# A change to a kernel

A Trainium2 kernel in raw Bass. Each change is traced through the code before it is run; then its result is given, and at the end why.

## The inputs

From the reference program:

~~~python
D_MODEL = 1024
BATCH = 1
SEQ = 512
DEPTH = 2
GRID_W = 64
CTX_LEN = 256
N_MOD = 6
LN_EPS = 1e-6
DEEPNORM_ALPHA = (2 * DEPTH) ** 0.25
DEEPNORM_BETA = (8 * DEPTH) ** -0.25
MLA_HEADS = 8
MLA_Q_RANK = 384
MLA_KV_RANK = 256
MLA_NOPE = 64
MLA_ROPE = 32
MLA_V = 64
MLA_SCALE = (MLA_NOPE + MLA_ROPE) ** -0.5
ROPE_BASE = 10000.0
ATTN_BLOCK = 128
GLA_HEADS = 4
GLA_DK = 64
GLA_DV = 128
GLA_GATE_RANK = 16
GLA_TAU = 16.0
GLA_CHUNK = 64
EV_WIDTHS = (MLA_Q_RANK, MLA_KV_RANK, MLA_ROPE,
             GLA_HEADS * GLA_DK, GLA_HEADS * GLA_DK, GLA_HEADS * GLA_DV, GLA_HEADS * GLA_DV,
             GLA_GATE_RANK, GLA_GATE_RANK)
EV_SPLITS = tuple(sum(EV_WIDTHS[:i + 1]) for i in range(len(EV_WIDTHS) - 1))
EV_IN = sum(EV_WIDTHS)
MIX_OUT = MLA_HEADS * MLA_V + GLA_HEADS * GLA_DV
RG_WIDTH = 1280
RG_BLOCKS = 10
RG_BW = RG_WIDTH // RG_BLOCKS
RG_CONV = 4
RG_CONV_LEFT = 2
RG_C = 8.0
PEER_HEADS = 8
PEER_NK = 128
PEER_N = PEER_NK * PEER_NK
PEER_TOPK = 16
~~~

The reference program's inputs, by name, type and shape:

~~~text
x: float32 [1, 512, 1024]
c: float32 [1, 1024]
ctx: float32 [1, 256, 1024]
c_ctx: float32 [1024]
mod_w: float32 [2, 1024, 6144]
mod_b: float32 [2, 6144]
ln_g: float32 [2, 2, 1024]
ln_b: float32 [2, 2, 1024]
ev_w_in: float32 [1, 1024, 2240]
ev_q_norm: float32 [1, 384]
ev_kv_norm: float32 [1, 256]
ev_w_uq: float32 [1, 384, 768]
ev_w_ukv: float32 [1, 256, 1024]
ev_gla_wa2: float32 [1, 2, 16, 256]
ev_gla_ba: float32 [1, 2, 256]
ev_gla_norm: float32 [1, 512]
ev_w_out: float32 [1, 1024, 1024]
od_w_in: float32 [1, 1024, 2560]
od_conv_w: float32 [1, 4, 1280]
od_conv_b: float32 [1, 1280]
od_gate_w: float32 [1, 2, 2, 10, 128, 128]
od_gate_b: float32 [1, 2, 2, 1280]
od_lambda: float32 [1, 2, 1280]
od_w_out: float32 [1, 1280, 1024]
peer_wq: float32 [2, 1024, 2048]
peer_k1: float32 [2, 128, 128]
peer_k2: float32 [2, 128, 128]
peer_u: float32 [2, 16384, 1024]
peer_v: float32 [2, 16384, 1024]
~~~

## The kernel

This version passes the check below. Parts that the changes do not touch are left out, as marked.

~~~python
from contextlib import ExitStack, contextmanager
from itertools import count
import itertools
import numpy as np
import concourse.bass as bass
from concourse import mybir
F32 = mybir.dt.float32
F16 = mybir.dt.float16
I32 = mybir.dt.int32
U32 = mybir.dt.uint32
ALU = mybir.AluOpType
ACT = mybir.ActivationFunctionType
# ... lines 13 to 34 left out
PCH = 128
# ... lines 36 to 810 left out
def project_and_norm(nc, io, mods, H, src, w_name, tiles, layer, which, tag, after=None, out=None, later=None, early={}):
# ... lines 812 to 817 left out
    with ExitStack() as c:
# ... lines 819 to 839 left out
        with signals(nc, "mvec_in", "shifting", "modulated", "turned", "high_done", "low_done", "vec_in", "prod", "read", "var_done", "rooted", "eps_set", "normed", "own", "stored",
# ... lines 841 to 845 left out
            with nc.Block() as block:
# ... lines 847 to 898 left out
                    for i in range(n + 3):
                        if w_name and i < n:
                            product(i)
                        if later and i < 2:
                            vector_product(i, 0)
                            vector_product(i, 1)
                        if after and i >= 3:
                            turn(i - 3)
                        if later and 3 <= i < 3 + 2 * (count - 2):
                            vector_product(2 + (i - 3) // 2, (i - 3) % 2)
                @block.scalar
                def _(act):
                    def high(i):
                        act.wait_ge(turned, i + 1)
                        nc.scalar.activation(hh[:, :, i * P:i * P + P], pt[i % 2][:, :, :], ACT.Copy).then_inc(high_done, 1)
                    act.wait_ge(eps_set, 1)
                    for i in range(n + 3):
                        if i < n:
                            act.wait_ge(var_done, i + 1)
                            nc.scalar.activation(mv[:, i % YB, 2:3], mv[:, i % YB, 1:2], ACT.Sqrt, bias=eps[:, :]).then_inc(rooted, 1)
                        if after and i >= 3:
                            high(i - 3)
                @block.vector
                def _(dve):
                    step = InOrder(dve, own)
                    nc.vector.memset(eps[:, :], EPS).then_inc(eps_set, 1)
                    dve.wait_ge(vec_in, 64)
                    def gather(i):
                        t, yi = tiles[i], y[i % YB]
                        if i >= YB:
                            dve.wait_ge(normed, i - YB + 1)
                        if w_name:
                            dve.wait_ge(prod, i + 1)
                            f = ps[i % 2][:, :]
                        else:
                            f = src[:, t, :]
                        nc.vector.tensor_tensor(yi[:, :], f, vec[1 if t < CTX_TILES else 0][:, :], ALU.mult).then_inc(read, 1)
                        dve.wait_ge(read, i + 1)
                        step(nc.vector.scalar_tensor_tensor(yi[:, :], H[:, t, :], ALPHA, yi[:, :], ALU.mult, ALU.add))
                        for h in range(2):
                            step.mark(nc.vector.bn_stats(stats[:, i % YB, h, :], yi[:, h * 512:h * 512 + 512]))
                        step.wait()
                        nc.vector.bn_aggr(mv[:, i % YB, 0:2], stats[:, i % YB, :, :].rearrange("p h s -> p (h s)")).then_inc(var_done, 1)
                    def scale(i):
                        dve.wait_ge(rooted, i + 1)
                        nc.vector.reciprocal(mv[:, i % YB, 3:4], mv[:, i % YB, 2:3])
                        step(nc.vector.scalar_tensor_tensor(y[i % YB][:, :], y[i % YB][:, :], mv[:, i % YB, 0:1], vec[2][:, :],
                                                            ALU.subtract, ALU.mult))
                        nc.vector.scalar_tensor_tensor(H[:, tiles[i], :], y[i % YB][:, :], mv[:, i % YB, 3:4], vec[3][:, :],
                                                       ALU.mult, ALU.add).then_inc(normed, 1)
                    def modulate(i):
                        t = tiles[i]
                        v = 1 if t < CTX_TILES else 0
                        dve.wait_ge(normed, i + 1)
                        if i == 0:
                            dve.wait_ge(mvec_in, 64)
                        if i >= 2:
                            dve.wait_ge(turned, i - 1)
                        nc.vector.scalar_tensor_tensor(rows_of(i)[:, :], mvec[:, 2 * v + 1, :], 1.0, H[:, t, :],
                                                       ALU.add, ALU.mult).then_inc(shifting, 1)
                        dve.wait_ge(shifting, i + 1)
                        nc.vector.tensor_tensor(rows_of(i)[:, :], rows_of(i)[:, :], mvec[:, 2 * v, :], ALU.add).then_inc(modulated, 1)
                    def low(i):
                        dve.wait_ge(high_done, i + 1)
                        nc.vector.tensor_tensor(hl[:, :, i * P:i * P + P], pt[i % 2][:, :, :], hh[:, :, i * P:i * P + P],
                                                ALU.subtract).then_inc(low_done, 1)
                    def vector_sum(x):
                        dve.wait_ge(mbias_in, 16)
                        dve.wait_ge(mprod, 2 * x + 2)
                        piece = mrows[:, x * D:x * D + D]
                        nc.vector.tensor_tensor(piece, piece, ps[x % 2][0:2, :], ALU.add).then_inc(madded, 1)
                    for i in range(n + 3):
                        if i < n:
                            gather(i)
                        if 1 <= i <= n:
                            scale(i - 1)
                        if after and 2 <= i <= n + 1:
                            modulate(i - 2)
                        if after and i >= 3:
                            low(i - 3)
# ... lines 979 to 985 stand in the diff
        self.ur, self.uh, self.ul, self.u_in, self.u_cut, self.u_split, self.first_cut = ur, uh, ul, u_in, u_cut, u_split, first_cut
        self.low_by = low_by
        self.cut = [16 if x == "dma" else 1 for x in low_by]
        self.split = [2 if x == "dma" else 1 for x in low_by]
        self.split_upto = list(itertools.accumulate(self.split))
@contextmanager
def table_ring(nc, layer):
    with ExitStack() as c:
        ring = lambda n, d: [c.enter_context(nc.sbuf_tensor(f"ca_{n}{b}{layer}", [P, KD, P], d)) for b in range(RING)]
        ur, uh, ul = ring("ur", F32), ring("uh", F16), ring("ul", F16)
        u_in0, u_in1, u_in2, u_in3, u_cut0, u_cut1, u_cut2, u_cut3, u_split, first_cut = c.enter_context(
            signals(nc, "u_in0", "u_in1", "u_in2", "u_in3", "u_cut0", "u_cut1", "u_cut2", "u_cut3", "u_split", "first_cut"))
        yield Ring(ur, uh, ul, (u_in0, u_in1, u_in2, u_in3), (u_cut0, u_cut1, u_cut2, u_cut3), u_split, first_cut,
                   LOW_BY[layer])
def peer_scores(nc, io, hh, hl, scores, layer, first_tile, ring):
    N = 2 * PH
    c0 = first_tile * P
    spans = [(a, min(512, TOK - c0 - a)) for a in range(0, TOK - c0, 512)]
    nt = TILES - first_tile
    with ExitStack() as c:
        w = [c.enter_context(nc.sbuf_tensor(f"sc_w{j}{layer}", [P, KD, P], F32)) for j in range(2)]
        wh = [c.enter_context(nc.sbuf_tensor(f"sc_wh{j}{layer}", [P, KD, P], F16)) for j in range(2)]
        wl = [c.enter_context(nc.sbuf_tensor(f"sc_wl{j}{layer}", [P, KD, P], F16)) for j in range(2)]
        zero = c.enter_context(nc.sbuf_tensor(f"sc_zero{layer}", [P, KD], F32))
        keys = c.enter_context(nc.sbuf_tensor(f"sc_keys{layer}", [P, 2, P], F32))
        qT = [c.enter_context(nc.sbuf_tensor(f"sc_qT{j}{layer}", [P, TOK], F32)) for j in range(2)]
        so = [c.enter_context(nc.sbuf_tensor(f"sc_so{j}{layer}", [P, nt, P], F32)) for j in range(2)]
        Q = [c.enter_context(nc.psum_tensor(f"sc_Q{j}{layer}", [P, 1024], F32)) for j in range(2)]
        S = [c.enter_context(nc.psum_tensor(f"sc_S{j}{layer}", [P, 8, P], F32)) for j in range(2)]
        with signals(nc, "keys_in", "w_in0", "w_in1", "q_prod", "q_copied", "s_prod", "s_copied", "stored0", "stored1",
                     "w_cut", "pown", "w_high") as (keys_in, w_in0, w_in1, q_prod, q_copied, s_prod, s_copied, stored0, stored1, w_cut, pown, w_high):
            w_in, stored = (w_in0, w_in1), (stored0, stored1)
            src = io["peer_wq"][layer]
            with nc.Block() as block:
                @block.sync
                def _(sp):
                    sp.dma_start(keys[:, :, :], io["peer_keys"][layer]).then_inc(keys_in, 16)
                    with sp.Fori(0, N // 2) as it:
                        for j in range(2):
                            sp.wait_ge(w_cut, it * 2 + (j + 1))
                            sp.dma_start(w[j][:, :, :], src[bass.ds(it * 2 + j, 1)].rearrange("o p (k m) -> p (o k) m", k=KD)).then_inc(w_in[j], 16)
                    for j in range(RING):
                        sp.dma_start(ring.ur[j][:, :, :], io["peer_u"][layer][j].rearrange("p (k n) -> p k n", k=KD)).then_inc(ring.u_in[j], 16)
                @block.gpsimd
                def _(pool):
                    step = InOrder(pool, pown)
                    step(nc.gpsimd.memset(zero[:, :], 0.0))
                    zeros = zero[:, :].unsqueeze(2).broadcast_to([P, KD, P])
                    pool.sem_inc(w_cut, 2)
                    pool.wait_ge(w_cut, 4)
                    with pool.Fori(1, N // 2) as it:
                        step.base, step.n = it * 2 - 1, 0
                        for j in range(2):
                            pool.wait_ge(w_in[j], it * 16 + 16)
                            pool.wait_ge(q_prod, it * 2 + (j + 1))
                            step(nc.gpsimd.tensor_tensor(wh[j][:, :, :], w[j][:, :, :], zeros, ALU.add))
                            nc.gpsimd.tensor_tensor(wl[j][:, :, :], w[j][:, :, :], wh[j][:, :, :], ALU.subtract).then_inc(w_cut, 1)
                @block.tensor
                def _(pe):
                    pe.sem_inc(q_prod, 2)
                    pe.wait_ge(keys_in, 16)
                    with pe.Fori(0, N // 2) as it:
                        for j in range(2):
                            pe.wait_ge(w_cut, it * 2 + (j + 3))
                            pe.wait_ge(q_copied, it * 2 + (j + 1))
                            for a, n in spans:
                                for k in range(KD):
                                    for x, (lhs, rhs) in enumerate(three_products(wh, wl, hh, hl)):
                                        last = nc.tensor.matmul(Q[j][:, a:a + n], lhs[j][:, k, :], rhs[:, k, a:a + n],
                                                                start=(k == 0 and x == 0), stop=(k == KD - 1 and x == 2))
                            last.then_inc(q_prod, 1)
                        for j in range(2):
                            pe.wait_ge(q_copied, it * 2 + (j + 3))
                            pe.wait_ge(s_copied, it * 2 + (j + 1))
                            for t in range(nt):
                                last = nc.tensor.matmul(S[j][:, t, :], qT[j][:, t * P:t * P + P], keys[:, j, :], start=True, stop=True)
                            last.then_inc(s_prod, 1)
                @block.scalar
                def _(act):
                    dst = scores.rearrange("t p (h k) -> p t h k", h=N)
# ... lines 1066 to 1107 left out
PRE = (12, 16)
def choose_and_activate(nc, io, ident, hh, hl, scores, gates, acts, chosen_rows, chosen_gates, layer, first_tile, kept, u_rows, dots, ring):
    c0 = first_tile * P
    NG = GATHERED[layer]
    HS = kept[0]
    NT = TOK - c0 - NG * P
# ... lines 1114 to 1118 left out
    E = STEPS // TURNS
    ahead, beside, midway_at = {4: (12, 16, 7), 3: (17, 19, 10)}[nt]
    ur, uh, ul, u_in, u_cut, u_split, low_by = ring.ur, ring.uh, ring.ul, ring.u_in, ring.u_cut, ring.u_split, ring.low_by
    first_cut, cut, split_upto = ring.first_cut, ring.cut, ring.split_upto
    CT = ahead + beside
    tail = PCH - CT * nt
    PARTS = 4
    pre = PRE[layer]
    tail -= pre
    SLOTS = NG * PH * PTOP
    by_step, BY_HEAD = {1: ([2] * STEPS, 2), 2: ([2, 3] * (STEPS // 2), 4)}[NG]
    upto_step = list(itertools.accumulate(by_step, initial=0))
    BY_STEPS = upto_step[STEPS]
    UG = 4
    BY_TILE = BY_STEPS + BY_HEAD * PH
    assert tail >= 0 and CT % RING == 0 and pre % RING == 0
    assert nt * BY_TILE - BY_HEAD * PH == SLOTS
    def chunk_of_dot(x):
        n, r = divmod(x, BY_TILE)
        if r < BY_STEPS:
            step = max(e for e in range(STEPS) if upto_step[e] <= r)
            return pre + ahead + n * CT + beside * (step + 1) // STEPS
        return pre + (n + 1) * CT + ahead // 2 + ahead * (r - BY_STEPS) // (2 * BY_HEAD * PH)
    low_at = lambda x: max(0, (2 * STEPS * x - 2 * STEPS + beside) // (2 * beside))
    with ExitStack() as c:
        sb = lambda n, s, d=F32: c.enter_context(nc.sbuf_tensor(f"ca_{n}{layer}", s, d))
        ga = [sb(f"ga{b}", [P, NT]) for b in range(2)]
        s = sb("s", [P, 2 * PH, P])
        top = sb("top", [P, PH, 2, PTOP])
        ti = sb("ti", [P, PH, 2, PTOP], U32)
        cand = sb("cand", [P, PH, CAND])
        ids = sb("ids", [P, 2, PH, PTOP], F16)
        best = sb("best", [P, 2, PH, 8])
        pos = sb("pos", [P, 2, PH, 8], U32)
        shifted_pos = sb("shifted_pos", [P, 2, PH * PTOP], U32)
        row_f = sb("row_f", [P, PH * PTOP])
        col_f = sb("col_f", [P, 4, PH * PTOP])
        places2 = sb("places2", [P, 2, 2, PH * 8, 2], F16)
        picked = sb("picked", [P, 2 * PH * 8 * PTOP], F16)
        ex = sb("ex", [P, 2, PH, 8])
        sm = sb("sm", [P, PH, 2])
        tick = sb("tick", [1, 1])
        sel = sb("sel", [P, 3, PH * PTOP])
        iota = sb("iota", [P, P], F16)
        cols = sb("cols", [P, 4, P], F16)
        iota32 = sb("iota32", [P, P])
        iota2 = sb("iota2", [P, P, 2], F16)
        unused = [x[:, a:a + B // 2, (TOK - 2 * P):TOK].rearrange("p a (n b) -> p a n b", b=2) for x in (hh, hl) for a in (0, B // 2)]
        equal = unused[0:2]
        hot = [[sb(f"hot{j}{part}", [P, B // 2, P, 2], F16) for part in range(2)] + [unused[2 + j]] for j in range(2)]
        stage = sb("stage", [P, P, P])
        ug = [sb(f"ug{x}", [P, D]) for x in range(UG - 1)] + [HS]
        A = [c.enter_context(nc.psum_tensor(f"ca_A{b}{layer}", [P, 512], F32)) for b in range(2)]
        hp = c.enter_context(nc.psum_tensor(f"ca_hp{layer}", [P, D], F32))
        G = [c.enter_context(nc.psum_tensor(f"ca_G{j}{layer}", [P, B, P], F32)) for j in range(2)]
        T = G[0][:, 0:3, :]
        names = ("act_stored0", "act_stored1", "issuing", "first_done", "gelu_done", "iota_in", "score_in", "s_read",
                 "shifted", "exped", "chosen", "turned", "cols_done", "hot_done", "prod", "read", "gate_stored",
                 "own", "gown", "pown", "rows_ready", "dotted") + tuple(f"ug_in{x}" for x in range(UG))
        with signals(nc, *names) as (
                act_stored0, act_stored1, issuing, first_done, gelu_done, iota_in, score_in, s_read,
                shifted, exped, chosen, turned, cols_done, hot_done, prod, read, gate_stored, own, gown, pown, rows_ready, dotted, *ug_in):
            act_stored = (act_stored0, act_stored1)
            u_src = io["peer_u"][layer]
            def schedule(eng, chunk, begin, midway, choose, step_of, store, unrolled=False):
                def gates_of(n):
                    done = 0
                    for e in range(STEPS):
                        while done * STEPS < beside * (e + 1):
                            chunk(n, pre + ahead + done)
                            done += 1
                        step_of(n, e)
                def choices_of(n, last):
                    for x in range(ahead):
                        if last is not None and x % 2 == 0 and x // 2 < PARTS:
                            store(last, x // 2)
                        chunk(n, pre + x)
                        if x == midway_at:
                            midway(n + NG)
                    choose(n)
                for x in range(pre):
                    chunk(0, x)
                    for g in range(NG):
                        if x == (pre // 2 if g == 0 else pre - 1):
                            midway(g)
                        if x == (pre // 2, pre - 1)[g] + (pre // 4 if NG == 1 else 0):
                            begin(g)
                def between(n):
                    begin(n + NG)
                    gates_of(n)
                    choices_of(n + 1, n)
                choices_of(0, None)
                if unrolled:
                    for n in range(nt - 1):
                        between(n)
                else:
                    with eng.Fori(0, nt - 1) as n:
                        between(n)
                gates_of(nt - 1)
                for x in range(PARTS):
                    store(nt - 1, x)
                for x in range(tail):
                    chunk(nt, pre + x)
            with nc.Block() as block:
                @block.sync
                def _(sp):
                    sp.dma_start(iota32[:, :], io["iota"]).then_inc(iota_in, 16)
                    for j in range(RING):
                        sp.wait_ge(first_cut, j + 1)
                        sp.dma_start(ur[j][:, :, :], u_src[RING + j].rearrange("p (k n) -> p k n", k=KD)).then_inc(u_in[j], 16)
                    with sp.Fori(2, PCH // RING) as k:
                        for j in range(RING):
                            sp.wait_ge(u_cut[j], k * cut[j] - cut[j])
                            sp.dma_start(ur[j][:, :, :], u_src[bass.ds(k * RING + j, 1)].rearrange("o p (k n) -> p (o k) n", k=KD)).then_inc(u_in[j], 16)
                @block.gpsimd
                def _(pool):
                    def low(k, j):
                        if low_by[j] == "gpsimd":
                            pool.wait_ge(u_split, k * split_upto[-1] + split_upto[j])
                            pool.wait_ge(first_done, k * RING + j + 1)
                            nc.gpsimd.tensor_tensor(ul[j][:, :, :], ur[j][:, :, :], uh[j][:, :, :], ALU.subtract).then_inc(u_cut[j], 1)
                        if low_by[j] == "dma":
                            pool.wait_ge(u_split, k * split_upto[-1] + split_upto[j])
                            pool.sem_inc(issuing, 1)
                            nc.gpsimd.dma_start(ul[j][:, :, :].rearrange("p k n -> p (k n)"), ur[j][:, :, :].rearrange("p k n -> p (k n)"),
                                                accum_op=ALU.add).then_inc(u_cut[j], 16)
                    def gather(x):
                        if x == UG - 1:
                            pool.wait_ge(rows_ready, 1)
                        elif x < UG:
                            pool.wait_ge(chosen, 1)
                        else:
                            pool.wait_ge(dotted, x - UG + 1)
                        if x % (PH * PTOP) == 0:
                            pool.wait_ge(chosen, x // (PH * PTOP) + 1)
                        pool.sem_inc(issuing, 1)
                        nc.gpsimd.indirect_dma_start(ug[x % UG][:, :], None, u_rows,
                                                     bass.IndirectOffsetOnAxis(ap=chosen_rows[:, x:x + 1], axis=0)).then_inc(ug_in[x % UG], 16)
                    issued = 0
                    for x in range(PCH):
                        if x >= RING:
                            low(x // RING, x % RING)
                        while issued < SLOTS and (pre if issued < UG else chunk_of_dot(issued - UG)) + 2 <= x:
                            gather(issued)
                            issued += 1
                    while issued < SLOTS:
                        gather(issued)
                        issued += 1
                @block.tensor
                def _(pe):
                    def chunk(n, x):
                        b, j = x % 2, x % RING
                        if isinstance(n, int) and n * CT + x < RING:
                            pe.wait_ge(first_cut, x + 1)
                        else:
                            pe.wait_ge(u_cut[j], n * (CT // RING * cut[j]) + x // RING * cut[j])
                        pe.wait_ge(gelu_done, n * CT + (x + 1))
                        for k in range(KD):
                            for x, (lhs, rhs) in enumerate(three_products(uh, ul, hh, hl)):
                                for a, w in spans:
                                    last = nc.tensor.matmul(A[b][:, a:a + w], lhs[j][:, k, :], rhs[:, k, a:a + w],
                                                            start=(k == 0 and x == 0), stop=(k == KD - 1 and x == 2))
                        last.then_inc(first_done, 1)
                    def choose(n):
                        pe.wait_ge(chosen, n + (1 + NG))
                        pe.wait_ge(read, n * STEPS + 2)
                        for x in range(3):
# ... lines 1286 to 1300 left out
                def _(act):
                    def cast(n, x):
# ... lines 1303 to 1305 left out
                        if low_by[j] == "dma":
# ... lines 1307 to 1316 left out
                    def load_scores(n):
                        act.wait_ge(s_read, n + 1)
                        tile = TILES - 2 - n if isinstance(n, int) and n + 1 < NG else n + (first_tile + 1 - NG)
# ... lines 1320 to 1345 left out
                def _(dve):
# ... lines 1347 to 1475 left out
                    def turn(n, k):
                        gstep.base, gstep.n = n * (STEPS * 2) + k * (E * 2) + 2, 0
                        for e in range(E):
# ... lines 1479 to 1491 left out
                            for x in range(beside):
                                if low_at(x) == k * E + e:
                                    low(n, pre + ahead + x)
# ... lines 1495 to 1503 left out
                    for g in range(NG):
                        choices(g, 0, g * (pre // NG), pre // NG, g)
                    choices(NG, 0, pre, ahead)
                    dve.wait_ge(rows_ready, 1)
                    for n in range(nt - 1):
                        gates_of(n)
                        choices(n + 1 + NG, n + 1, pre, ahead, None, n * BY_TILE + BY_STEPS)
                    gates_of(nt - 1)
                    for x in range(tail):
                        low(nt, pre + x)
PICK_STEPS = 2 + 3 + 5 + 3 + 2 * (2 + 1) + 2 + 3
CHOICE_STEPS = 1 + (5 * 2 * PH + 4) + 1 + (4 + 1) + (5 * PH + 4) + PICK_STEPS + 3
def combine_with_dots(nc, io, gates, acts, chosen_rows, chosen_gates, dots, ACC, layer, first_tile, mods, early, halves):
# ... lines 1517 to 1520 left out
    GC = 4
    NG = PCH // GC
# ... lines 1523 to 1525 left out
    EACH = PH * PTOP // NG
# ... lines 1527 to 1533 left out
    with ExitStack() as c:
# ... lines 1535 to 1552 left out
        with signals(nc, *names) as sems:
# ... lines 1554 to 1558 left out
            with nc.Block() as block:
                @block.sync
                def _(sp):
# ... lines 1562 to 1583 left out
                    with sp.Fori(1, NG // 2) as it:
# ... lines 1585 to 1588 left out
                def _(pool):
# ... lines 1590 to 1610 left out
                    with pool.Fori(0, NG // 2 - 1) as it:
                        period(it * 2, 0)
                        period(it * 2 + 1, 1)
                    period(NG - 2, 0)
                @block.scalar
                def _(act):
# ... lines 1617 to 1635 left out
                    with act.Fori(0, NG // 2 - 1) as it:
                        casts(it * 2 + 1, 1, it)
                        casts(it * 2 + 2, 0, it + 1)
                    casts(NG - 1, 1, NG // 2 - 1)
                    act.wait_ge(summed, SLOTS * NG)
# ... lines 1641 to 1644 left out
                def _(pe):
                    pe.sem_inc(second_done, 2 * NP)
                    with pe.Fori(0, NG // 2) as it:
# ... lines 1648 to 1659 left out
                def _(dve):
# ... lines 1661 to 1717 left out
                    with dve.Fori(0, NG // 2 - 1) as it:
                        period(it * 2, 0, True)
                        period(it * 2 + 1, 1, True)
                    period(NG - 2, 0, True)
                    period(NG - 1, 1, False)
# ... lines 1723 to 1954 left out
def peer(nc, io, mods, dram, H, kept, hh, hl, ident, layer, first_tile, after=None, out=None, later=None):
# ... lines 1956 to 2090 left out
~~~

## The check

Each version is built for the chip and then run in the instruction-level simulator with its race detector on. The run must end, and the outputs must be finite and agree with the reference within bounds. A version can fail by a data race, a semaphore race, a deadlock, NaN or inf, wrong values, a read of memory that it has not written, or a refusal by the build. The simulator fills memory that was never written with NaN and refuses most reads of bytes that still belong to an earlier tile. The race detector takes semaphore waits and drains, with what follows from them, as order. Queue order serves between TensorE's matmuls and transposes, except in the row-tile case below; on another engine it does not order a compute instruction's write after an earlier compute instruction's read, whatever the distance. It also counts as data races, when nothing orders them, two engines on one PSUM bank and 32-partition quadrant, reads included; two matmuls from different row tiles of one tiling mode into one bank and quadrant; and two Pool instructions in which different Q7 cores both read or both write the same 16 partitions, the cores being counted from each operand's start partition. A wait on an engine's compute instruction covers its earlier compute instructions. Most reads of SBUF or PSUM bytes last written under another tensor's name are refused, padding included.

## Change 1, to the kernel above

~~~diff
--- before.py
+++ after.py
@@ -979,7 +979,7 @@
                         if later and i in (3, 4, 7, 8):
                             vector_sum((3, 4, 7, 8).index(i))
 RING = 4
-LOW_BY = (("dma", "vector", "dma", "vector"), ("dma", "vector", "dma", "vector"))
+LOW_BY = (("vector",) * 4, ("vector",) * 4)
 GATHERED = (2, 1)
 class Ring:
     def __init__(self, ur, uh, ul, u_in, u_cut, u_split, first_cut, low_by):
~~~

### Trace

1. The one hunk changes `LOW_BY` from `("dma", "vector", "dma", "vector")` to four `"vector"` entries, for both layers. It reaches `low_by`, `cut`, `split`, `split_upto`, the semaphores `u_cut0..3`, `u_split`, `issuing`, and the writers of `ul[0]` and `ul[2]`. No shape or tile changes.

2. Derived constants. Before: `cut` = [16,1,16,1], `split` = [2,1,2,1], `split_upto` = [2,3,5,6]. After: `cut` = [1,1,1,1], `split` = [1,1,1,1], `split_upto` = [1,2,3,4]. Both lists follow `low_by` by comprehension, so slots 0 and 2 take the numbers that slots 1 and 3 already had.

3. Refill of `ur`. SP issues `sp.wait_ge(u_cut[j], k * cut[j] - cut[j])`. At k=2, j=0 this asks for 1, meaning chunk 4 was cut; at k=16 for 15, and at k=31 for 30. Chunks 0 to 3 report on `first_cut`, and k=1 waits `first_cut, j + 1`. With one increment per vector cut, the value is reached exactly when chunk k-1 of that slot is cut. DMA and vector increments do not share a semaphore, since `u_cut` is per slot.

4. TensorE. `pe.wait_ge(u_cut[j], n * (CT // RING * cut[j]) + x // RING * cut[j])`. Layer 0 has CT = 12+16 = 28, nt = 4. For n=0, x=4: 1. For n=1, x=12: 7+3 = 10, and the chunk is 28+12 = 40, round 10, slot 0. The last chunk, 127, is n=4, x=15: 28+3 = 31, the last cut of slot 3. Layer 1 has CT = 36, nt = 3, so n=3, x=19 gives 27+4 = 31. Consistent.

5. Does Pool still cut slots 0 and 2? Its `low` tests `"gpsimd"` and `"dma"`; neither matches, so the accumulate DMA and its waits on `u_split` disappear. The cut must come from the vector queue, whose calls `low(n, pre + ahead + x)` and `low(nt, pre + x)` run over every x. The body of that `low` is in lines left out; its vector path already serves slots 1 and 3.

6. What leaves with the removed block: `pool.wait_ge(u_split, ...)` had also paced the gathers. Do they need it? `gather(0)` waits `chosen, 1`. `gather(3)` writes `HS` and waits `rows_ready, 1`. `gather(4)` waits `dotted, 1`, so `ug[0]` has been consumed. At x=128, `chosen >= 2` covers the next tile's ids. For layer 0, SLOTS = 2*8*16 = 256 and the last gather, 255, waits `dotted, 252`, again the previous user of `ug[3]`. Each buffer has its own `ug_in`. The pacing carried no data order.

7. `issuing` is now incremented only by gathers. No printed line waits on it; lines left out may, and the verdict does not lean on that.

8. Could VectorE deadlock by waiting for even chunks in its own program? A vector cut of chunk x needs the ScalarE cast of x and TensorE's release of x-4. `G` is two tensors beside `A` (2 banks) and `hp` (2), leaving 4 banks; B=8 and STEPS=16 fit that. In layer 0, beside=16 gives `low_at(x)` = x-1 for x>=1, and 0 for x=0. Chunk 24 is cut at step 0 just before chunk 25, whose wait is already there and demands a later cast. Mid-trip, x=8 sits at step 7, the same offset as x=9 at step 8. In layer 1, beside=19, `low_at` gives steps 0,0,1,2,3 for x=0..4, again about one chunk before use. TensorE cannot be starved by a cut placed before the cut it needs next, and no printed cycle appears.

9. First ring. `u_split` counts chunks 0 to 3 too, since Pool's formula at k=1, j=0 adds a full `split_upto[-1]`. That total falls from 6 to 4. The incrementing lines are left out; the stored `self.split` gives them the per-slot number. No mismatch is shown.

10. Reuse hazards and values. A vector cut reads `ur`, `uh` and writes `ul` in SBUF, legal on VectorE. The `u_cut` increment then releases `ur`, and it follows the cast through `u_split`. The difference `ur - uh` rounded once to F16 is at least as accurate as adding by DMA into a rounded `-uh`. With the accumulating DMA gone, its read-modify-write of `ul` raises no question.

11. Weighing: no fault is found. The riskiest new access is the VectorE write of `ul[0]` and `ul[2]` against TensorE's reads, forward-ordered by TensorE's `u_cut[j]` wait with `cut[j]` = 1. The remaining risk is a hard-coded count in lines left out. The forecast is a pass, probably somewhat slower on VectorE.

Verdict before the run: it passes the check (chance of passing: 88 in 100).

### Result

The version deadlocked.

~~~text
DeadlockException: Deadlock detected!
simulate(): machine quiescent with 8 timeline(s) still parked — deadlock:
  Core 0: DVE waits for ACT, ACT waits for PE, PE waits for DVE.
  The program has branches, so an instruction said to be still to come may never run.
  Core 0: DVE is stuck at I-11508 (TensorReduce, kernel.py:1459): exped_17 (Sem161) is 0 and must be >= 1. ACT I-10437 (Activation, kernel.py:1323) would add 1, but comes 4 instructions after I-10432, where ACT is stuck; 3 more instructions would add to it.
  Core 0: ACT is stuck at I-10432 (EventSemaphore, just before kernel.py:1314): first_done_17 (Sem155) is 10 and must be >= 11. PE I-6061 (Matmult, kernel.py:1279) would add 1, but comes 24 instructions after I-6037, where PE is stuck; 121 more instructions would add to it.
  Core 0: PE is stuck at I-6037 (EventSemaphore, just before kernel.py:1279): u_cut2_15 (Sem136) is 0 and must be >= 1. DVE I-11517 (TensorTensor, kernel.py:1357) would add 1, but comes 5 instructions after I-11508, where DVE is stuck; 30 more instructions would add to it.
  Core 0: PL is stuck at I-4597 (EventSemaphore, just before kernel.py:1255): chosen_17 (Sem162) is 0 and must be >= 1. DVE I-11514 (EventSemaphore, just before kernel.py:1357) would add 1, but comes 3 instructions after I-11508, where DVE is stuck; 5 more instructions would add to it.
  ... the rest is left out
~~~

## Trying a fix

The message shows a ring in layer 0. DVE, in its first choice, waits for `exped` 1. ACT, four instructions before that increment, waits for `first_done` 11. PE is at slot 2's `u_cut` 1, which is chunk 6; DVE's cut comes five instructions after its blocked reduce. With pre = 12 and NG = 2, `choices(g, 0, g * (pre // NG), pre // NG, g)` gives choice 0 chunks 0 to 5, but `schedule` calls `midway(0)` after `chunk(0, 6)`. The old DMA cut of slot 2 let chunk 6 pass; `LOW_BY` moved it to DVE. The repair must put choice 0's exponential after chunk 5. `begin(0)`, likely the next score load, has the same offset and moves too, since choice 1 may want scores before cutting chunk 6.

~~~diff
--- before.py
+++ after.py
@@ -1200,7 +1200,7 @@
                     chunk(0, x)
                     for g in range(NG):
-                        if x == (pre // 2 if g == 0 else pre - 1):
+                        if x == (pre // 2 - NG + 1 if g == 0 else pre - 1):
                             midway(g)
-                        if x == (pre // 2, pre - 1)[g] + (pre // 4 if NG == 1 else 0):
+                        if x == (pre // 2 - NG + 1, pre - 1)[g] + (pre // 4 if NG == 1 else 0):
                             begin(g)
                 def between(n):
~~~

Layer 0 now calls `midway(0)` and `begin(0)` after chunk 5, the last one that choice 0 cuts, so neither needs chunk 6. The second pair stays at chunk 11. With NG = 1 both positions are unchanged, and no count changes. The main risk is a second cycle in layer 1, where chunks 8 and 26 precede an exponential and even slots are now DVE's; the placement of cuts inside `choices` is left out. A pass is somewhat more likely than not. Chance of passing: 72 in 100.

The patched version passed the check.

The pass confirms that layer 0 no longer closes the ring and that layer 1's unchanged positions work; the patched version was not run on a chip. It cures the fault, giving up chunk 6's place before the exponential. "must put choice 0's exponential after chunk 5" is too strong: cutting chunk 6 inside choice 0 would also do. Moving `begin(0)` rests on a guess at left-out lines and was not tested alone. That `midway(0)` issues the exponential, and that `first_done` 11 stands for chunk 6, is also read from left-out lines; the instruction order and counts in the message and the pass agree with it.

## Why change 1 failed

An engine may be made to finish a chunk before it answers a handshake only if the owner of that chunk's cut can reach the cut without the answer. The rule follows from in-order queues with blocking waits. Before the change Pool cut chunk 6 after a `u_split` wait alone, ahead of its first gather at x = 14, so VectorE's wait did not hold it back.

A chip would hang as well: the queues in the ring wait for semaphore values that can never be reached, and the Trainium skill on hangs lists unsatisfiable waits.

The trace in hindsight. Step 8 went wrong. It asked the right question but tested only the `beside` chunks with `low_at` and wrote "no printed cycle appears". The prologue was never run.

Step 5 prepared this by saying that `low(n, pre + ahead + x)` and `low(nt, pre + x)` "run over every x". They cover only the gate chunks and the tail; the chunks before them go through `choices`. Setting its arguments beside the positions of `midway(g)` in `schedule` exposes the mismatch.

Step 6 examined the removed Pool block for data order only, not for the independence that Pool gave VectorE.

The counts in steps 3 and 4 hold: the patched version passed with them unchanged.

To carry over. When work moves from an independent queue onto an engine that also takes part in a handshake, list for the prologue as well as the loop which chunk each engine reaches before that handshake. No engine may need, before it answers, a chunk that its new owner produces only afterwards.
